# A change to a kernel

A Trainium2 kernel in raw Bass. Each change is traced through the code before it is run; then its result is given, and at the end why.

## The inputs

From the reference program:

~~~python
D_MODEL = 1024
BATCH = 1
SEQ = 512
DEPTH = 1
HEAD_DIM = 64
RWKV_HEADS = D_MODEL // HEAD_DIM
RWKV_WIDTH = RWKV_HEADS * HEAD_DIM
DECAY_LORA = 64
AAA_LORA = 64
GATE_LORA = 160
RWKV_COLS = 3 * RWKV_WIDTH + DECAY_LORA + AAA_LORA + GATE_LORA
GN_EPS = 64e-5
ATTN_PAIRS = ((128, 1), (512, 4), (2048, 16))
ATTN_GROUPS = 3
ATTN_HEADS_PER_GROUP = 4
ATTN_HEADS = ATTN_GROUPS * ATTN_HEADS_PER_GROUP
ATTN_WIDTH = ATTN_HEADS * HEAD_DIM
N_BRANCHES = 2
IN_COLS = RWKV_COLS + 3 * ATTN_WIDTH + N_BRANCHES * D_MODEL
D_FF = 2816
RMS_EPS = 1e-6
NEG_INF = -1e30
DEPTH_2 = 2
CTX_LEN = 256
GRID_W = 64
Q_BLOCK = 128
ROPE_THETA = 10000.0
EPS = 1e-6
MLA_HEADS = 6
MLA_Q_RANK = 256
MLA_KV_RANK = 128
MLA_NOPE = 64
MLA_ROPE = 32
MLA_V = 64
MLA_WIDTH = MLA_HEADS * MLA_V
GQA_HEADS = 6
GQA_KV_HEADS = 2
GQA_HEAD_DIM = 64
GQA_WIDTH = GQA_HEADS * GQA_HEAD_DIM
CONV_CH = 256
CONV_K = 31
MIX_WIDTH = MLA_WIDTH + GQA_WIDTH + CONV_CH
L_MLA_KV = 0
L_MLA_KR = L_MLA_KV + MLA_KV_RANK
def setup_inputs(seed=0):
    out = dict(first_inputs(seed))
    for name, value in second_inputs(seed + 1).items():
        if name != "x":
            out[name + "_2"] = value
    return out
def setup_inputs(seed=0):
    import zlib
    import numpy as np
    out = dict(_drawn_inputs(seed))
    spreads = {}
    factors = {'b_gate': 4.732,
     'rwkv_w2': 8.0,
     'rwkv_a0': 5.392,
     'rwkv_ln_b': 8.0,
     'attn_q_norm': 8.0,
     'attn_k_norm': 8.0,
     'ctx_2': 7.542,
     'c_ctx_2': 2.899,
     'norm_w_2': 8.0,
     'b_mod_2': 6.935,
     'mla_q_norm_2': 8.0,
     'mla_w_uq_2': 3.855,
     'mla_kv_norm_2': 8.0,
     'gqa_q_norm_2': 8.0,
     'gqa_k_norm_2': 8.0,
     'conv_dw_b_2': 8.0,
     'conv_ln_w_2': 8.0,
     'conv_ln_b_2': 8.0,
     'conv_pw_b_2': 8.0}
    for name, (base, spread) in spreads.items():
        noise = np.random.default_rng([zlib.crc32(name.encode()), seed]).standard_normal(out[name].shape)
        drawn = base * np.exp(spread * noise) if base else spread * noise
        out[name] = __import__('jax').numpy.asarray(drawn.astype(out[name].dtype))
    for name, factor in factors.items():
        out[name] = (out[name] * factor).astype(out[name].dtype)
    return out
~~~

## The kernel

This version passes the check below. Parts that the changes do not touch are left out, as marked.

~~~python
from contextlib import ExitStack
import itertools
import numpy as np
import concourse.bass as bass
from concourse import mybir
F32 = mybir.dt.float32
F32R = mybir.dt.float32r
I32 = mybir.dt.int32
ACT = mybir.ActivationFunctionType
ALU = mybir.AluOpType
AX = mybir.AxisListType.X
P = 128
D = 1024
T = 512
TC = 256
TT = T + TC
KT = D // P
HD = 64
D_FF = 2816
# ... lines 20 to 34 left out
BLOCKS = T // P
# ... lines 36 to 38 left out
MLA_HEADS, MLA_NOPE, MLA_ROPE, MLA_V = 6, 64, 32, 64
MLA_Q_RANK, MLA_KV_RANK = 256, 128
GQA_HEADS, GQA_KV = 6, 2
CONV_CH, CONV_K = 256, 31
HALO = CONV_K // 2
Y_TILES = 8
KB = TT // P
# ... lines 46 to 50 left out
LORA_BLOCKS = 3
ROUND_ORDER = "SSSSS" + 12 * "M" + "S"
# ... lines 53 to 60 stand in the diff
    SMALL2_AT[step] = PW0
    PW0 += 2 if step[0] == "q" else 1
# ... lines 63 to 65 left out
    out, at = {}, 0
# ... lines 67 to 80 left out
COL = columns()
def rope_tables(dim):
    r = dim // 2
    half = r // 2
    freqs = (np.float32(ROPE_THETA) ** (-np.arange(half, dtype=np.float32) / np.float32(half))).astype(np.float32)
    t = np.arange(T)
    cos, sin, partner = np.zeros((dim, T), np.float32), np.zeros((dim, T), np.float32), np.zeros(dim, int)
    for d in range(dim):
        pos = (t // GRID_W if d < r else t % GRID_W).astype(np.float32)
        ang = pos * freqs[d % half]
        first = d % r < half
        cos[d] = np.cos(ang)
        sin[d] = np.sin(ang) * (-1 if first else 1)
        partner[d] = d + half if first else d - half
    return cos, sin, partner
def constant_arrays():
    p = np.arange(P)[:, None]
    f = np.arange(P)[None, :]
    eye = np.eye(P, dtype=np.float32)
    ones = np.ones((P, P), np.float32)
    heads = (p // HD == f // HD).astype(np.float32)
    s = p % HD
    c = np.arange(CHUNK)[None, :]
    before = (s < c).astype(np.float32)
    upto = (s <= c).astype(np.float32)
    after = (s > c).astype(np.float32)
# ... lines 107 to 122 left out
    first = np.concatenate([square[:, 3 * P:], scan, masks], 1)
    cos, sin, partner = rope_tables(MLA_ROPE)
# ... lines 125 to 128 left out
    kr = np.concatenate([sin, sin, cos, cos], 0)
    cos, sin, partner = rope_tables(HD)
    swap = np.zeros((P, P), np.float32)
# ... lines 132 to 134 left out
    second = np.concatenate([mla, kr, np.concatenate([cos, cos], 0), swap, np.concatenate([sin, sin], 0)], 1)
    return square[:, :3 * P], first, levels, second
EARLY = 6
# ... lines 138 to 144 left out
SC = {"mla": 0, "kr": TT, "cos": TT + T, "swap": TT + 2 * T, "total": TT + 2 * T + P}
# ... lines 146 to 151 left out
        self.index = {n: k for k, n in enumerate(self.names)}
        assert len(self.index) == len(self.names)
        counter.total += len(self.names) * times
    def at(self, name, i=0):
        return self.sem, self.base + self.index[name] + 1 + i * len(self.names)
    def before(self, name, i):
        assert self.base + self.index[name] + 1 > len(self.names), "a wait below one"
        return self.sem, self.base + self.index[name] + 1 - len(self.names) + i * len(self.names)
    def last(self):
        return self.sem, self.base + len(self.names) * self.times
    def inc(self, name):
        assert self.names[self.next % len(self.names)] == name, (self.names[self.next % len(self.names)], name)
        self.next += 1
        return self.sem, 1
class Stage:
    def __init__(self, k, blocks, pe=(), act=(), dve=(), times=1):
        self.k, self.b0, self.times = k, k.blocks, times
        self.entry = {"pe": (k.pe.sem, k.pe.total), "act": (k.act.sem, k.act.total), "dve": (k.dve.sem, k.dve.total)}
        self.pe, self.act, self.dve = Steps(k.pe, pe, times), Steps(k.act, act, times), Steps(k.dve, dve, times)
        k.blocks += blocks * times
    def enter(self, eng, mine):
        for name, (sem, count) in self.entry.items():
            if count:
                eng.wait_ge(sem, count)
        if mine != "pe" and self.b0:
            eng.wait_ge(self.k.blocks_used, self.b0)
def block_kernel(nc, xT, ctxT, vec, square, first, levels, trig, lora, wstream, outT):
    nblocks = wstream.shape[0]
    with ExitStack() as ctx:
        sem = lambda name: ctx.enter_context(nc.semaphore(name))
        class K:
            pe, act, dve = Counter(sem("tensor_steps")), Counter(sem("scalar_steps")), Counter(sem("vector_steps"))
            blocks_used = sem("blocks_used")
# ... lines 185 to 195 left out
        at = [-(-nc.sbuf_base // 64) * 64]
# ... lines 197 to 204 left out
        VEC = fixed("VEC", [P, COL["total"]])
        SQC = fixed("SQC", [P, 3 * P])
# ... lines 207 to 209 left out
        at[0] = max(at[0], shared_at + 4 * SC["total"])
        TRIG = nc.alloc_sbuf_tensor_at("TRIG", [P, SC["total"]], F32, offset=shared_at)
        EPS, TABLE = fixed("EPS", [P, 2]), fixed("TABLE", [P, 2])
# ... lines 213 to 218 left out
        at[0] = -(-at[0] // 64) * 64
# ... lines 220 to 232 left out
        psum = [ctx.enter_context(nc.psum_tensor(f"psum{i}", [P, 2, 512], F32)) for i in range(4)]
        bank = [psum[i // 2][:, i % 2, :] for i in range(8)]
        two_banks = [psum[i][:, :, :].rearrange("p a n -> p (a n)") for i in range(4)]
        col = lambda name, i=0, rows=slice(0, P): VEC[rows, bass.ds(COL[name] + i, 1)]
        eye, ones, heads = SQC[:, 0:P], SQC[:, P:2 * P], SQC[:, 2 * P:3 * P]
        HALVES = slice(0, UNITS // 2 * P), slice(UNITS // 2 * P, UNITS * P)
        def round_block(act, q, i=0, nb=0):
            act.wait_ge(raw_full[q % 2], 16 * (q // 2 + 1) + i * (8 * nb))
            if q >= 2:
                act.wait_ge(k.blocks_used, q - 1 + i * nb)
            for z, half in enumerate(HALVES):
                if q == 0 and z == 1:
                    act.wait_ge(second_in, 16)
                act.activation(WHI[:, q % 2, half], RAW[:, q % 2, half], ACT.Copy).then_inc(rounded, 1)
        def tile_of(t, slot, u, m=P):
            return t[:, slot, u * P:u * P + m]
        def product(pe, out, slot, units, hi, lo, last, ready=None, second=None):
            mm = None
            for n, (u, kt) in enumerate(units):
                first, end = n == 0, n == len(units) - 1
                if ready:
                    ready(kt)
                if second and u == UNITS // 2:
                    pe.wait_ge(*second)
                pe.matmul(out, tile_of(WHI, slot, u), hi(kt), start=first and last[0], stop=False)
                pe.matmul(out, tile_of(WHI, slot, u), lo(kt), start=False, stop=False)
                mm = pe.matmul(out, tile_of(WLO, slot, u), hi(kt), start=False, stop=end and last[1])
            return mm
        WHOLE = (True, True)
        def block_ready(pe, q, i=0, nb=0):
            pe.wait_ge(split, 2 * (q + 1) + i * (2 * nb))
# ... lines 264 to 266 left out
        def block_out(eng, q, i=0, nb=0):
            eng.wait_ge(k.blocks_used, q + 1 + i * nb)
# ... lines 269 to 293 left out
            dve.tensor_copy(ROOTN[:, 0:w], out[:, 0:w]).then_inc(*st.dve.inc("first"))
            dve.wait_ge(*st.dve.at("first"))
            dve.tensor_tensor(ROOTN[:, 0:w], ROOTN[:, 0:w], out[:, 2 * KB:2 * KB + w], ALU.add).then_inc(*st.dve.inc("both"))
# ... lines 297 to 619 left out
        PER_LAYER = MODS // LAYERS
# ... lines 621 to 655 left out
        ALLK = [(u, u) for u in range(KT)]
        PRO_BLOCKS = LORA_BLOCKS + STREAMED
        def paired_blocks(pe, b0, parts):
            block_ready(pe, b0)
            block_ready(pe, b0 + 1)
            for t in range(KT):
                for g, (norm, hi, lo, outs) in enumerate(parts):
                    pe.wait_ge(*norm.dve.at(f"lo{g}_{t}"))
                    for q in range(2):
                        mm = product(pe, outs[q], (b0 + q) % 2, [(t, t)], hi, lo, (t == 0, t == KT - 1))
                        if t == KT - 1 and g == len(parts) - 1:
                            mm.then_inc(k.blocks_used, 1)
# ... lines 668 to 1198 left out
        att_at.at = after_yh
        YBHI, YBLO = att_at("YBHI", [P, AT_TILES, T], F32R), att_at("YBLO", [P, AT_TILES, T], F32R)
        after_yb = att_at.at
        att_at.at = after_pairs
        SQA, VCH, RNA = (att_at(n, [P, 2, T]) for n in ("SQA", "VCH", "RNA"))
        att_at.at = after_pairs
# ... lines 1205 to 1212 left out
        att_at.at = pbuf_at
# ... lines 1214 to 1326 left out
        NU = len(UNITS_AT)
# ... lines 1328 to 1535 left out
        SIN = place("SIN", [P, T], xc_at - 4 * T)
# ... lines 1537 to 1547 left out
        def merge_tensor(pe, st):
            A, V = st.act, st.dve
            before = {6: att.act.at(f"u{NU - 1}"), 7: att.dve.at(f"pa{EARLY - 1}")}
# ... lines 1551 to 1560 left out
        def merge_scalar(act, st):
            A, V = st.act, st.dve
            before = {"ga": "pa7"}
            for b, (q, n) in enumerate(merge_blocks()):
# ... lines 1565 to 1568 left out
                if b and q[0] == "g":
# ... lines 1570 to 1573 left out
                    act.activation(G0[:, :] if q == "ga" else second_gate(n), bank[merge_bank(q, n)], ACT.Sigmoid,
                                   bias=col("b_gate", n + (KT if q == "gb" else 0))).then_inc(*A.inc(f"{q}{n}"))
# ... lines 1576 to 1599 left out
        def out_tensor(pe, f):
# ... lines 1601 to 1603 left out
            for t in range(KT):
# ... lines 1605 to 1607 left out
                product(pe, bank[4 + t % 2], (st.b0 + t) % 2, [(n, n) for n in MERGE_ORDER], lambda t: MHI[:, t, :],
                        lambda t: MLO[:, t, :], WHOLE, None if t else merged).then_inc(k.blocks_used, 1)
# ... lines 1610 to 1617 left out
        def out_vector(dve, f):
            st = f.pre
            st.enter(dve, "dve")
            for t in range(KT):
                block_out(dve, st.b0 + t)
                dve.tensor_tensor(X[:, t, :], bank[4 + t % 2], X[:, t, :], ALU.add).then_inc(*st.dve.inc(f"x{t}"))
                gained_vector(dve, f, t)
                added_vector(dve, f, t)
        class Layer:
            def __init__(self, l):
# ... lines 1628 to 1631 left out
                self.gain = Stage(k, 0, (), (), ("gain",))
                self.norm = Norm(HFB, *[
                    ((lambda t, src=src: src[:, t, :]), n, (lambda t, at=at, n=n: H2HI[:, t, at:at + n]),
# ... lines 1635 to 1646 stand in the diff
                self.heads = Stage(k, 1, pe, act, dve)
                self.rest = Stage(k, 0, (), (), ["zero"])
                self.sources = [(X, T)] if self.last else [(X, T), (XC, TC)]
# ... lines 1650 to 1669 stand in the diff
                            dve += [f"ri {name}"]
                            if name == "mq":
                                dve += ["f mq0", "f mq1", "lo mq"]
                                act += ["hi mq"]
# ... lines 1674 to 1676 left out
                        elif kind == "swap":
                            dve += [f"{n} {name}" for n in ("cos", "sin", "rope")]
                            act += [f"ctx {name}"] if name == "gk" or not self.last else []
                        else:
                            dve += ["gv tokens"]
                    if tile == "kr":
# ... lines 1683 to 1688 stand in the diff
                act = ["kn0", "kn1", "silu0", "silu1", "kn2", "kn3", "hi", "kn4", "kn5", "hi6", "hi7"]
                dve = ["ri", "normed", "q0", "q1", "q2", "kr0", "kr1", "kr2", "q3", "kr3", "kr4", "kr5", "lo", "q4", "q5", "y6", "y7", "lo6", "lo7"]
# ... lines 1691 to 1694 left out
            def heads_steps(self):
# ... lines 1696 to 1698 left out
                def scored(j):
                    parts = ("l", "h") if us[2 * j][3] < BLOCKS else ("h",)
# ... lines 1701 to 1705 left out
                for j in range(n):
                    low = us[2 * j][3] < BLOCKS
                    parts = ("l", "h") if low else ("h",)
# ... lines 1709 to 1719 left out
        H2HI, H2LO = sa("H2HI", [P, KT, TT], F32R), sa("H2LO", [P, KT, TT], F32R)
        after_h2 = sa.at
        KAG, VAG = sa("KAG", [P, TT]), sa("VAG", [P, KB, GQA_KV, HD])
        QAG = sa("QAG", [P, GQA_HEADS // GQA_KV, TT])
        gates_at = sa.at
        GATES = sa("GATES", [P, Y_TILES, TT])
        CW = HALO + T + HALO + TC + HALO
        SPAN = T + HALO + TC
        cin_at = sa.at
        CIN = sa("CIN", [P, 2, CW + 3])
        cacc_at = sa.at
        CACC = sa("CACC", [P, 2, SPAN + 1])
# ... lines 1732 to 1736 left out
        RW, SQ2, RN = sa("RW", [P, 4, TT]), sa("SQ2", [P, 2, TT]), sa("RN", [P, 2, TT])
# ... lines 1738 to 1751 left out
        def gain_vector(dve, L):
            st = L.gain
            st.enter(dve, "dve")
            for c in range(2):
                at = L.l * MOD_TILES + KT
                ins = dve.scalar_tensor_tensor(out=MG[:, :, c:c + 1], in0=MOD[:, at:at + KT, c:c + 1], scalar=1.0,
                                               in1=VEC[:, COL[f"norm{L.l}"]:COL[f"norm{L.l}"] + KT].rearrange("p (t o) -> p t o", o=1),
                                               op0=ALU.add, op1=ALU.mult)
# ... lines 1760 to 1783 stand in the diff
                    if kind == "sum":
                        i = NORM_AT[name]
# ... lines 1786 to 1832 stand in the diff
                    if kind == "sum":
                        i = NORM_AT[name]
                        t0 = Layer.NORMED[i][1][0]
                        act.wait_ge(*S.at(s))
                        if i >= 2:
# ... lines 1838 to 1845 stand in the diff
                            act.wait_ge(*V.at("f mq1"))
                            act.activation(CQHI[:, :, 0:w], RW[:, 0:2, 0:w], ACT.Copy).then_inc(*A.inc("hi mq"))
                        if name == "mkv":
                            act.wait_ge(*V.at("f mkv"))
                            act.activation(CKHI[:, 0:w], RW[:, 2, 0:w], ACT.Copy).then_inc(*A.inc("hi mkv"))
                    elif kind == "swap" and (name == "gk" or not L.last):
                        tile_at = Layer.NORMED[NORM_AT[name]][1][0]
# ... lines 1853 to 1858 stand in the diff
            l = L.l
            st.enter(dve, "dve")
            if L.l == 0:
# ... lines 1862 to 1873 stand in the diff
                    w = L.tokens(tiles_of[0])
                    rn = RN[:, i % 2, :]
                    if kind == "sum":
                        dve.wait_ge(*A.at(f"sd {name}"))
                        dve.reciprocal(rn[:, 0:w], rn[:, 0:w]).then_inc(*V.inc(f"ri {name}"))
                        dve.wait_ge(*V.at(f"ri {name}"))
                        for m, tt in enumerate(tiles_of):
                            rw = RW[:, tt % 4, 0:w]
                            gain = col(f"mla_q{l}", m) if name == "mq" else col(f"mla_kv{l}") if name == "mkv" else col(f"gqa_{name[1]}{l}")
                            dve.scalar_tensor_tensor(out=rw, in0=rw, scalar=gain, in1=rn[:, 0:w], op0=ALU.mult, op1=ALU.mult)\
                               .then_inc(*V.inc(f"f mq{m}" if name == "mq" else f"f {name}"))
# ... lines 1885 to 1889 left out
                    else:
                        rw = RW[:, tiles_of[0] % 4, 0:T]
                        dst = KAG[:, 0:T] if name == "gk" else QAG[:, int(name[2]), 0:T]
# ... lines 1893 to 1899 stand in the diff
                    lo, up = slice(0, HD), slice(HD, P)
                    trig_of = lambda s: TRIG[s, SC["kr"]:SC["kr"] + T]
                    dve.wait_ge(*A.at(f"copy{t}"))
                    dve.tensor_tensor(KR[up, 0:T], RW[lo, t % 4, 0:T], trig_of(lo), ALU.mult).then_inc(*V.inc("kr sin"))
                    dve.tensor_tensor(RW[up, t % 4, 0:T], RW[up, t % 4, 0:T], trig_of(up), ALU.mult).then_inc(*V.inc("kr cos"))
                    dve.wait_ge(*V.at("kr cos"))
                    dve.tensor_tensor(KR[up, 0:T], KR[up, 0:T], RW[up, t % 4, 0:T], ALU.add).then_inc(*V.inc("kr rope"))
                    dve.tensor_copy(KR[up, T:], RW[up, t % 4, T:]).then_inc(*V.inc("kr ctx"))
                if tile in ("cg0", "cg1"):
                    dve.wait_ge(*A.at(f"copy{t}"))
                    dve.wait_ge(*V.at("pads"))
                    for at, n, _ in L.parts_of(t):
# ... lines 1912 to 1999 stand in the diff
        def conv_sum(pe, L, src, b0, placed):
            for m, (at, n, place_at) in enumerate(conv_parts(L)):
                for i in range(2):
# ... lines 2003 to 2009 stand in the diff
                pe.sem_inc(k.blocks_used)
            def ready(at):
                if at % UNITS == 0:
                    block_ready(pe, st.b0 + at // UNITS)
                return (st.b0 + at // UNITS) % 2, at % UNITS
# ... lines 2015 to 2027 stand in the diff
                mm.then_inc(*S.inc(f"kn{h}"))
            for kind, h in SMALL2:
# ... lines 2030 to 2041 left out
        def small_scalar(act, L):
# ... lines 2043 to 2045 left out
            cp = conv_parts(L)
            def key(h):
                act.wait_ge(*S.at(f"kn{h}"))
                for at, w, b in ((0, T, 4), (T, TC, 6)):
                    ins = act.activation(KAM[0:MLA_NOPE, h, at:at + w], bank[b + h % 2][0:MLA_NOPE, 0:w], ACT.Copy)
                ins.then_inc(*A.inc(f"kn{h}"))
# ... lines 2052 to 2054 left out
            for i in range(2):
                for at, n, place_at in cp:
                    ins = act.activation(RW[:, i, at:at + n], CACC[:, i, place_at:place_at + n], ACT.Silu,
                                         scale=col(f"cln_w{l}", i), bias=col(f"cln_b{l}", i))
# ... lines 2059 to 2063 left out
            act.activation(CHI2[:, :, 0:L.width], RW[:, 0:2, 0:L.width], ACT.Copy).then_inc(*A.inc("hi"))
# ... lines 2065 to 2067 left out
            for i in range(2):
                act.wait_ge(*V.at(f"y{6 + i}"))
                act.activation(YHI[:, 6 + i, 0:L.width], YC[:, i, 0:L.width], ACT.Copy).then_inc(*A.inc(f"hi{6 + i}"))
            round_block(act, L.out.b0)
        def small_vector(dve, L):
# ... lines 2073 to 2075 left out
            cp = conv_parts(L)
            def queries(*hs):
                for h in hs:
                    dve.wait_ge(*S.at(f"q{h}"))
                    for at, w in L.parts:
                        ins = dve.tensor_tensor(QAM[:, h, at:at + w], bank[1 - h % 2 + (2 if at else 0)][:, 0:w],
                                                TRIG[:, SC["mla"] + at:SC["mla"] + at + w], ALU.mult)
                    ins.then_inc(*V.inc(f"q{h}"))
# ... lines 2084 to 2090 stand in the diff
                c = CACC[:, :, place_at:place_at + n]
                ins = dve.tensor_tensor(c, c, two_of(RN[:, 0, at:at + n]), ALU.mult)
# ... lines 2093 to 2123 left out
        def heads_tensor(pe, L):
# ... lines 2125 to 2177 left out
            def head_values():
                small, slot, nv = L.small, st.b0 % 2, MLA_HEADS * MLA_V
# ... lines 2180 to 2379 left out
        def _(sp):
# ... lines 2381 to 2395 left out
            for t0, t1 in RESULTS:
                sp.wait_ge(*final.dve.at(f"out{t1 - 1}"))
                sp.dma_start(outT[:, t0:t1, :], OUT[:, t0:t1, :]).then_inc(out_done, 16)
            sp.wait_ge(out_done, len(RESULTS) * 16)
        @block.gpsimd
        def _(pool):
            pool.memset(EPS[:, 0:1], RMS_EPS).then_inc(filled, 1)
            pool.memset(EPS[:, 1:2], GN_EPS).then_inc(filled, 1)
            for s in range(2):
                for z, half in enumerate(HALVES):
                    pool.wait_ge(rounded, 2 * s + z + 1)
                    pool.tensor_tensor(WLO[:, s, half], RAW[:, s, half], WHI[:, s, half].bitcast(F32), ALU.subtract).then_inc(split, 1)
            with pool.Fori(1, nblocks // 2) as i:
                for s in range(2):
                    for z, half in enumerate(HALVES):
                        pool.wait_ge(rounded, i * 4 + (2 * s + z + 1))
                        pool.tensor_tensor(WLO[:, s, half], RAW[:, s, half], WHI[:, s, half].bitcast(F32), ALU.subtract).then_inc(split, 1)
        @block.tensor
        def _(pe):
# ... lines 2415 to 2422 left out
            ffn_tensor(pe, ffn2)
            pe.wait_ge(trig_in, 16)
# ... lines 2425 to 2431 stand in the diff
            final_tensor(pe, final)
        @block.scalar
        def _(act):
# ... lines 2435 to 2437 left out
            act.activation(CS[:, :, :], c2, ACT.Silu).then_inc(*cond.act.inc("silu"))
            act.wait_ge(*cond.act.at("silu"))
            act.activation(CHL[:, :, 0:2], CS[:, :, :], ACT.Copy).then_inc(*cond.act.inc("hi"))
# ... lines 2441 to 2456 left out
            ffn_scalar(act, ffn2)
            act.wait_ge(ctx_in, 16)
# ... lines 2459 to 2465 stand in the diff
            final_scalar(act, final)
        @block.vector
        def _(dve):
            dve.wait_ge(vec_in, 16)
            dve.wait_ge(*cond.act.at("hi"))
            dve.tensor_tensor(CHL[:, :, 2:4], CS[:, :, :], CHL[:, :, 0:2].bitcast(F32), ALU.subtract).then_inc(*cond.dve.inc("lo"))
# ... lines 2472 to 2486 left out
            dve.wait_ge(ctx_in, 16)
            for L in layers:
# ... lines 2489 to 2495 stand in the diff
            final_vector(dve, final)
        return k
# ... lines 2498 to 2520 left out
def stream(a):
    def ffn(n):
        w = a[f"ffn{n}_w_in"][0]
        gate, up, down = blocks_of(w[:, :D_FF]), blocks_of(w[:, D_FF:]), blocks_of(a[f"ffn{n}_w_out"][0])
# ... lines 2525 to 2560 left out
def second_layer(a, l):
    w = a["w_in_2"][l]
    cut = np.cumsum([0, MLA_Q_RANK, MLA_KV_RANK, MLA_ROPE, GQA_KV * HD, GQA_KV * HD, GQA_HEADS * HD, 2 * CONV_CH, D])
    mq, mkv, kr, gk, gv, gq, conv, gate = (w[:, cut[i]:cut[i + 1]] for i in range(8))
    partner = rope_tables(MLA_ROPE)[2]
    kr = np.concatenate([kr[:, partner]] * 2 + [kr] * 2, 1)
    def heads_in_order(m, axis):
        return np.concatenate([np.take(m, range(h * HD, (h + 1) * HD), axis) for h in GQA_ORDER], axis)
    g0, g1 = MLA_HEADS * MLA_V, MLA_HEADS * MLA_V + GQA_HEADS * HD
# ... lines 2570 to 2576 stand in the diff
    ukv = a["mla_w_ukv_2"][l].reshape(MLA_KV_RANK, MLA_HEADS, MLA_NOPE + MLA_V)
    small = []
    for kind, h in SMALL2:
        small += [uq[t * P:(t + 1) * P, h] for t in range(2)] if kind == "q" else [ukv[:, h, :MLA_NOPE]]
# ... lines 2581 to 2631 left out
def layout(a):
    square, first, levels, second = constant_arrays()
# ... lines 2634 to 2643 left out
    ins = [nc.dram_tensor(f"in_{name}", v.shape, mybir.dt.from_np(v.dtype), kind="ExternalInput").ap() for name, v in arrays.items()]
# ... lines 2645 to 2648 left out
~~~

## The check

Each version is built for the chip and then run in the instruction-level simulator with its race detector on. The run must end, and the outputs must be finite and agree with the reference within bounds. A version can fail by a data race, a semaphore race, a deadlock, NaN or inf, wrong values, a read of memory that it has not written, or a refusal by the build. The simulator fills memory that was never written with NaN and refuses most reads of bytes that still belong to an earlier tile.

## Change 1, to the kernel above

~~~diff
--- before.py
+++ after.py
@@ -53,8 +53,11 @@
 ATT_BLOCKS = 3 * (AT_TILES - 2)
 MERGE_BLOCKS = 4 * KT
 OUT_BLOCKS = KT
-WIN2 = ["mq0", "mq1", "mkv", "kr", "gk", "gv", "gq0", "gq1", "gq2", "ca0", "cg0", "ca1", "cg1"]
+WIN2 = ["ca0", "cg0", "ca1", "cg1", "mq0", "mq1", "mkv", "kr", "gk", "gv", "gq0", "gq1", "gq2"]
 GATE2_BLOCKS = Y_TILES
+FRONT2 = len(WIN2) + GATE2_BLOCKS
+TAPS_AFTER = {2: (0, 7), 3: (0, 8), 4: (0, 8), 5: (0, 8), 13: (1, 6), 14: (1, 6), 15: (1, 6), 16: (1, 6), 17: (1, 7)}
+MEAN_AFTER, VAR_AFTER = 18, 19
 SMALL2 = [(kind, int(h)) for kind, h in (s.split() for s in "q 0,kn 0,kn 1,q 1,kn 2,kn 3,q 2,q 3,kn 4,kn 5,q 4,q 5".split(","))]
 SMALL2_AT, PW0 = {}, 0
 for step in SMALL2:
@@ -1635,12 +1638,7 @@
                      (lambda t, at=at, n=n: H2LO[:, t, at:at + n]), (lambda t, c=c: MG[:, t, c:c + 1]),
                      (lambda t, c=c: MOD[:, l0 + t, c:c + 1])) for c, (src, at, n) in enumerate(((X, 0, T), (XC, T, TC)))])
                 pe, act, dve = self.win_steps()
-                self.win = Stage(k, len(WIN2), pe, act, dve)
-                self.gate = Stage(k, 2, (), ("gate0", "gate1"), (), GATE2_BLOCKS // 2 - 1)
-                self.taps = Stage(k, 0, (), (), ["first0", "first1"])
-                self.tap = Stage(k, 0, (), (), ["tap0", "tap1"], CONV_K - 2)
-                self.tap_out = Stage(k, 0, (), (), ["conv0", "conv1"])
-                self.turn = Stage(k, 2, ("mean", "var"), ("gate6", "sq", "sd", "gate7"), ("dev",))
+                self.win = Stage(k, FRONT2, pe, act, dve)
                 pe, act, dve = self.small_steps()
                 self.small = Stage(k, SMALL2_BLOCKS, pe, act, dve)
                 pe, act, dve = self.heads_steps()
@@ -1650,20 +1648,27 @@
                 self.out = Stage(k, 2, (), [f"{n}{z}" for z in range(2) for n in ("sq", "cq")[:len(self.parts)]],
                                  [f"{n}{z}" for z in range(2) for n in ("a", "b")[:len(self.parts)] + ("x", "c")[:len(self.parts)]], KT // 2)
             def parts_of(self, t):
-                return [(0, T, t % 2)] + ([(T, TC, 2 + t % 2)] if not self.last or WIN2[t] in ("mkv", "kr", "gk", "gv") else [])
+                if self.last and (t >= len(WIN2) or WIN2[t] not in ("mkv", "kr", "gk", "gv")):
+                    return [(0, T, bank[t % 2])]
+                return [(0, T, bank[t % 2]), (T, TC, bank[2 + t][:, 0:TC] if t < 2 else bank[2][:, t % 2 * TC:(t % 2 + 1) * TC])]
             def tokens(self, t):
                 return sum(n for _, n, _ in self.parts_of(t))
-            NORMED = (("mq", (0, 1)), ("mkv", (2,)), ("gk", (4,)), ("gq0", (6,)), ("gq1", (7,)), ("gq2", (8,)))
+            NORMED = (("mq", (4, 5)), ("mkv", (6,)), ("gk", (8,)), ("gq0", (10,)), ("gq1", (11,)), ("gq2", (12,)))
             def win_plan(self):
-                return {2: ["sum mq"], 3: ["sum mkv"], 5: ["sum gk"], 6: ["gv tokens", "swap gk"], 7: ["sum gq0"],
-                        8: ["swap gq0", "sum gq1"], 9: ["swap gq1", "sum gq2"], 11: ["swap gq2"]}
+                return {6: ["sum mq"], 7: ["sum mkv"], 9: ["sum gk"], 10: ["gv tokens"], 11: ["swap gk", "sum gq0"],
+                        12: ["sum gq1"], 13: ["swap gq0", "sum gq2"], 14: ["swap gq1"], 15: ["swap gq2"]}
             def win_steps(self):
-                pe = [s for t in range(len(WIN2)) for s in self.win_plan().get(t, ())]
+                pe = []
                 act, dve = [], ["pads"]
-                norm_of = {ts[-1]: name for name, ts in self.NORMED}
-                for t, tile in enumerate(WIN2):
-                    act += [f"copy{t}"] + ([f"sq{t}"] if tile not in ("kr", "gv", "ca0", "cg0", "ca1", "cg1") else [])
+                taken = [0, 0]
+                for t in range(FRONT2):
+                    tile = WIN2[t] if t < len(WIN2) else None
+                    if tile:
+                        act += [f"copy{t}"] + ([f"sq{t}"] if tile not in ("kr", "gv", "ca0", "cg0", "ca1", "cg1") else [])
+                    else:
+                        act += [f"gate{t - len(WIN2)}"]
                     for s in self.win_plan().get(t, ()):
+                        pe += [s]
                         kind, name = s.split(" ")
                         if kind == "sum":
                             act += [f"sd {name}"]
@@ -1683,6 +1688,18 @@
                         dve += ["kr sin", "kr cos", "kr rope", "kr ctx"]
                     if tile in ("cg0", "cg1"):
                         dve += [tile]
+                    if t in TAPS_AFTER:
+                        i, n = TAPS_AFTER[t]
+                        dve += [f"tap{i}_{s}" for s in range(taken[i], taken[i] + n)]
+                        taken[i] += n
+                    if t == MEAN_AFTER:
+                        pe += ["mean"]
+                        dve += ["dev"]
+                        act += ["csq"]
+                    if t == VAR_AFTER:
+                        pe += ["var"]
+                        act += ["csd"]
+                assert taken == [CONV_K, CONV_K]
                 return pe, act, dve
             def small_steps(self):
                 pe = [f"{kind}{h}" for kind, h in SMALL2] + ["pw0", "pw1"]
@@ -1760,24 +1777,25 @@
             ins.then_inc(*st.dve.inc("gain"))
             dve.wait_ge(*st.dve.at("gain"))
         NORM_AT = {name: n for n, (name, _) in enumerate(Layer.NORMED)}
-        SQ_SLOT = {0: 0, 1: 1, 2: 0, 4: 1, 6: 0, 7: 1, 8: 0}
+        SQ_SLOT = {4: 0, 5: 1, 6: 0, 8: 1, 10: 0, 11: 1, 12: 0}
+        sum_bank = lambda at: bank[5 if at else 4]
         def win_tensor(pe, L):
             st = L.win
             A, V, S = st.act, st.dve, st.pe
             tokens_of = lambda at, n: (lambda u: H2HI[:, u, at:at + n], lambda u: H2LO[:, u, at:at + n])
-            paired = [(at, n, b) for at, n, b in L.parts_of(0)]
-            paired_blocks(pe, st.b0, [(L.norm.st, *tokens_of(at, n), (bank[b][:, 0:n], bank[b + 1][:, 0:n])) for at, n, b in paired])
-            for t in range(len(WIN2)):
+            paired_blocks(pe, st.b0, [(L.norm.st, *tokens_of(at, n), (out[:, 0:n], second[:, 0:n]))
+                                      for (at, n, out), (_, _, second) in zip(L.parts_of(0), L.parts_of(1))])
+            for t in range(FRONT2):
                 if t >= 2:
-                    pe.wait_ge(*A.at(f"copy{t - 2}"))
-                    if f"sq{t - 2}" in A.index:
-                        pe.wait_ge(*A.at(f"sq{t - 2}"))
-                if t >= 2:
+                    before = t - 2
+                    pe.wait_ge(*A.at(f"copy{before}" if before < len(WIN2) else f"gate{before - len(WIN2)}"))
+                    if f"sq{before}" in A.index:
+                        pe.wait_ge(*A.at(f"sq{before}"))
                     second = half_ready(pe, st.b0 + t)
-                    for at, n, b in L.parts_of(t):
+                    for at, n, out in L.parts_of(t):
                         if at:
                             pe.wait_ge(*L.norm.st.dve.at(f"lo1_{KT - 1}"))
-                        mm = product(pe, bank[b][:, 0:n], (st.b0 + t) % 2, ALLK, *tokens_of(at, n), WHOLE, None, None if at else second)
+                        mm = product(pe, out[:, 0:n], (st.b0 + t) % 2, ALLK, *tokens_of(at, n), WHOLE, None, None if at else second)
                     mm.then_inc(k.blocks_used, 1)
                 for s in L.win_plan().get(t, ()):
                     kind, name = s.split(" ")
@@ -1786,47 +1804,61 @@
                         tiles_of = Layer.NORMED[i][1]
                         if i:
                             pe.wait_ge(*A.at(f"sd {Layer.NORMED[i - 1][0]}"))
+                        if name == "gq0":
+                            pe.wait_ge(*V.at("gv tokens"))
                         pe.wait_ge(*A.at(f"sq{tiles_of[-1]}"))
-                        for at, n, b in L.parts_of(tiles_of[0]):
+                        for at, n, _ in L.parts_of(tiles_of[0]):
                             for m, tt in enumerate(tiles_of):
-                                mm = pe.matmul(bank[4 + b // 2][:, 0:n], ones if name in ("mq", "mkv") else heads,
+                                mm = pe.matmul(sum_bank(at)[:, 0:n], ones if name in ("mq", "mkv") else heads,
                                                SQ2[:, SQ_SLOT[tt], at:at + n], start=m == 0, stop=m == len(tiles_of) - 1)
                     elif kind == "swap":
                         tile = Layer.NORMED[NORM_AT[name]][1][0]
                         pe.wait_ge(*V.at(f"f {name}"))
-                        pe.wait_ge(*V.at("gv tokens" if name == "gk" else f"sin {Layer.NORMED[NORM_AT[name] - 1][0]}"))
-                        mm = pe.matmul(bank[6], TRIG[:, SC["swap"]:SC["swap"] + P], RW[:, tile % 4, 0:T], start=True, stop=True)
+                        if name == "gk":
+                            pe.wait_ge(*A.at("copy1"))
+                        else:
+                            pe.wait_ge(*V.at(f"sin {Layer.NORMED[NORM_AT[name] - 1][0]}"))
+                        mm = pe.matmul(bank[3], TRIG[:, SC["swap"]:SC["swap"] + P], RW[:, tile % 4, 0:T], start=True, stop=True)
                     else:
-                        pe.wait_ge(*A.at("copy5"))
+                        pe.wait_ge(*A.at("copy9"))
+                        pe.wait_ge(*A.at("sd gk"))
                         for b in range(KB):
-                            mm = pe.transpose(two_banks[3][:, b * P:(b + 1) * P], RW[:, 5 % 4, b * P:(b + 1) * P], eye)
+                            mm = pe.transpose(two_banks[2][:, b * P:(b + 1) * P], RW[:, 9 % 4, b * P:(b + 1) * P], eye)
                     mm.then_inc(*S.inc(s))
-        RW_LAST = {0: ("dve", "lo mq"), 1: ("dve", "lo mq"), 2: ("dve", "lo mkv"), 3: ("dve", "kr ctx"), 4: ("act", "ctx gk"),
-                   5: ("pe", "gv tokens"), 6: ("dve", "rope gq0"), 7: ("dve", "rope gq1"), 8: ("dve", "rope gq2")}
+                if t == MEAN_AFTER:
+                    pe.wait_ge(*V.at(f"tap1_{CONV_K - 1}"))
+                    conv_sum(pe, L, CACC, 4, True).then_inc(*S.inc("mean"))
+                if t == VAR_AFTER:
+                    pe.wait_ge(*A.at("csq"))
+                    conv_sum(pe, L, SQ2, 6, False).then_inc(*S.inc("var"))
+        RW_LAST = {0: "cg0", 1: "cg0", 2: "cg1", 3: "cg1", 4: "lo mq", 5: "lo mq", 6: "lo mkv", 7: "kr ctx", 8: "rope gk"}
         def win_scalar(act, L):
             st = L.win
             A, V, S = st.act, st.dve, st.pe
+            cp = conv_parts(L)
             st.enter(act, "act")
-            for t, tile in enumerate(WIN2):
+            for t in range(FRONT2):
                 block_out(act, st.b0 + t)
                 round_block(act, st.b0 + t + 2)
-                if t >= 4:
-                    eng, name = RW_LAST[t - 4]
-                    act.wait_ge(*{"dve": V, "pe": S, "act": A}[eng].at(name))
-                    if t - 4 in (6, 7, 8) and not L.last:
-                        act.wait_ge(*A.at(f"ctx {WIN2[t - 4]}"))
-                    if t - 4 == 4:
-                        act.wait_ge(*V.at("rope gk"))
-                for at, n, b in L.parts_of(t):
-                    ins = act.activation(RW[:, t % 4, at:at + n], bank[b][:, 0:n], ACT.Sigmoid if tile in ("cg0", "cg1") else ACT.Copy)
-                ins.then_inc(*A.inc(f"copy{t}"))
+                if t >= len(WIN2):
+                    for at, n, out in L.parts_of(t):
+                        ins = act.activation(GATES[:, t - len(WIN2), at:at + n], out[:, 0:n], ACT.Silu)
+                    ins.then_inc(*A.inc(f"gate{t - len(WIN2)}"))
+                else:
+                    if t >= 4:
+                        act.wait_ge(*V.at(RW_LAST[t - 4]))
+                        if WIN2[t - 4] == "gk":
+                            act.wait_ge(*A.at("ctx gk"))
+                    for at, n, out in L.parts_of(t):
+                        ins = act.activation(RW[:, t % 4, at:at + n], out[:, 0:n], ACT.Sigmoid if WIN2[t] in ("cg0", "cg1") else ACT.Copy)
+                    ins.then_inc(*A.inc(f"copy{t}"))
                 if t in SQ_SLOT:
                     before = [u for u in range(t) if SQ_SLOT.get(u) == SQ_SLOT[t]]
                     if before:
                         name = [nm for nm, ts in Layer.NORMED if before[-1] in ts][0]
                         act.wait_ge(*S.at(f"sum {name}"))
-                    for at, n, b in L.parts_of(t):
-                        ins = act.activation(SQ2[:, SQ_SLOT[t], at:at + n], bank[b][:, 0:n], ACT.Square)
+                    for at, n, out in L.parts_of(t):
+                        ins = act.activation(SQ2[:, SQ_SLOT[t], at:at + n], out[:, 0:n], ACT.Square)
                     ins.then_inc(*A.inc(f"sq{t}"))
                 for s in L.win_plan().get(t, ()):
                     kind, name = s.split(" ")
@@ -1838,8 +1870,8 @@
                             prev = Layer.NORMED[i - 2][0]
                             act.wait_ge(*V.at(f"rope {prev}" if prev[0] == "g" else f"lo {prev}"))
                         size = {"mq": MLA_Q_RANK, "mkv": MLA_KV_RANK}.get(name, HD)
-                        for at, n, b in L.parts_of(t0):
-                            ins = act.activation(RN[:, i % 2, at:at + n], bank[4 + b // 2][:, 0:n], ACT.Sqrt, scale=1.0 / size, bias=EPS[:, 0:1])
+                        for at, n, _ in L.parts_of(t0):
+                            ins = act.activation(RN[:, i % 2, at:at + n], sum_bank(at)[:, 0:n], ACT.Sqrt, scale=1.0 / size, bias=EPS[:, 0:1])
                         ins.then_inc(*A.inc(f"sd {name}"))
                         w = L.tokens(t0)
                         if name == "mq":
@@ -1853,6 +1885,16 @@
                         act.wait_ge(*V.at(f"f {name}"))
                         dst = KAG[:, T:] if name == "gk" else QAG[:, int(name[2]), T:]
                         act.activation(dst, RW[:, tile_at % 4, T:], ACT.Copy).then_inc(*A.inc(f"ctx {name}"))
+                if t == MEAN_AFTER:
+                    act.wait_ge(*V.at("dev"))
+                    for at, n, place_at in cp:
+                        ins = act.activation(SQ2[:, :, at:at + n], CACC[:, :, place_at:place_at + n], ACT.Square)
+                    ins.then_inc(*A.inc("csq"))
+                if t == VAR_AFTER:
+                    act.wait_ge(*S.at("var"))
+                    for m, (at, n, _) in enumerate(cp):
+                        ins = act.activation(RN[:, 0, at:at + n], bank[6 + m][:, 0:n], ACT.Sqrt, scale=1.0 / CONV_CH, bias=EPS[:, 0:1])
+                    ins.then_inc(*A.inc("csd"))
         def win_vector(dve, L):
             st = L.win
             A, V, S = st.act, st.dve, st.pe
@@ -1862,12 +1904,30 @@
                 dve.wait_ge(trig_in, 16)
                 dve.wait_ge(sin_in, 16)
             dve.memset(CIN[:, :, :], 0.0).then_inc(*V.inc("pads"))
-            for t, tile in enumerate(WIN2):
+            taken = [0, 0]
+            span = T if L.last else SPAN
+            acc = [two_banks[3][:, 0:span], bank[7][:, 0:span] if L.last else two_banks[2][:, 0:span]]
+            def taps(i, n):
+                for s in range(taken[i], taken[i] + n):
+                    weight = col(f"dw_w{l}", i * CONV_K + s)
+                    if s == 0:
+                        dve.wait_ge(*V.at(f"cg{i}"))
+                        if i:
+                            dve.wait_ge(*A.at("sd gq2"))
+                        ins = dve.tensor_scalar(acc[i], CIN[:, i, 0:span], weight, col(f"dw_b{l}", i), ALU.mult, ALU.add)
+                    else:
+                        dve.wait_ge(*V.at(f"tap{i}_{s - 1}"))
+                        ins = dve.scalar_tensor_tensor(out=acc[i] if s < CONV_K - 1 else CACC[:, i, 0:span], in0=CIN[:, i, s:s + span],
+                                                       scalar=weight, in1=acc[i], op0=ALU.mult, op1=ALU.add)
+                    ins.then_inc(*V.inc(f"tap{i}_{s}"))
+                taken[i] += n
+            for t in range(FRONT2):
+                tile = WIN2[t] if t < len(WIN2) else None
                 for s in L.win_plan().get(t, ()):
                     kind, name = s.split(" ")
                     if kind == "tokens" or s == "gv tokens":
                         dve.wait_ge(*S.at(s))
-                        dve.tensor_copy(VAG[:, :, :, :].rearrange("p b g n -> p (b g n)"), two_banks[3][:, 0:TT]).then_inc(*V.inc(s))
+                        dve.tensor_copy(VAG[:, :, :, :].rearrange("p b g n -> p (b g n)"), two_banks[2][:, 0:TT]).then_inc(*V.inc(s))
                         continue
                     i = NORM_AT[name]
                     tiles_of = Layer.NORMED[i][1]
@@ -1893,7 +1953,7 @@
                         dve.wait_ge(*V.at(f"f {name}"))
                         dve.tensor_tensor(dst, rw, TRIG[:, SC["cos"]:SC["cos"] + T], ALU.mult).then_inc(*V.inc(f"cos {name}"))
                         dve.wait_ge(*S.at(s))
-                        dve.tensor_tensor(rn[:, 0:T], bank[6], SIN[:, :], ALU.mult).then_inc(*V.inc(f"sin {name}"))
+                        dve.tensor_tensor(rn[:, 0:T], bank[3], SIN[:, :], ALU.mult).then_inc(*V.inc(f"sin {name}"))
                         dve.wait_ge(*V.at(f"sin {name}"))
                         dve.tensor_tensor(dst, dst, rn[:, 0:T], ALU.add).then_inc(*V.inc(f"rope {name}"))
                 if tile == "kr":
@@ -1912,88 +1972,14 @@
                         to = HALO + at + (HALO if at else 0)
                         ins = dve.tensor_tensor(CIN[:, int(tile[2]), to:to + n], RW[:, (t - 1) % 4, at:at + n], RW[:, t % 4, at:at + n], ALU.mult)
                     ins.then_inc(*V.inc(tile))
-        def gate_tensor(pe, L):
-            st, E = L.gate, L.turn
-            tokens_of = lambda at, w: (lambda u: H2HI[:, u, at:at + w], lambda u: H2LO[:, u, at:at + w])
-            with pe.Fori(0, GATE2_BLOCKS // 2 - 1) as i:
-                for n in range(2):
-                    pe.wait_ge(*st.act.before(f"gate{n}", i))
-                    block_ready(pe, st.b0 + n, i, 2)
-                    for at, w in L.parts:
-                        mm = product(pe, bank[1 - n + (2 if at else 0)][:, 0:w], (st.b0 + n) % 2, ALLK, *tokens_of(at, w), WHOLE)
-                    mm.then_inc(k.blocks_used, 1)
-            pe.wait_ge(*st.act.at("gate0", GATE2_BLOCKS // 2 - 2))
-            block_ready(pe, E.b0)
-            for at, w in L.parts:
-                mm = product(pe, bank[1 + (2 if at else 0)][:, 0:w], E.b0 % 2, ALLK, *tokens_of(at, w), WHOLE)
-            mm.then_inc(k.blocks_used, 1)
-            pe.wait_ge(*L.tap_out.dve.at("conv1"))
-            conv_sum(pe, L, CACC, 4, True).then_inc(*E.pe.inc("mean"))
-            pe.wait_ge(*st.act.at("gate1", GATE2_BLOCKS // 2 - 2))
-            block_ready(pe, E.b0 + 1)
-            half = KT // 2 if L.last else KT
-            mm = product(pe, bank[0], (E.b0 + 1) % 2, ALLK[:half], *tokens_of(0, T), (True, not L.last))
-            pe.wait_ge(*E.act.at("sq"))
-            conv_sum(pe, L, SQ2, 6, False).then_inc(*E.pe.inc("var"))
-            if L.last:
-                mm = product(pe, bank[0], (E.b0 + 1) % 2, ALLK[half:], *tokens_of(0, T), (False, True))
-            else:
-                mm = product(pe, bank[2][:, 0:TC], (E.b0 + 1) % 2, ALLK, *tokens_of(T, TC), WHOLE)
-            mm.then_inc(k.blocks_used, 1)
-        def gate_scalar(act, L):
-            st, E = L.gate, L.turn
-            cp = conv_parts(L)
-            st.enter(act, "act")
-            def gate(tile, b):
-                for at, w in L.parts:
-                    ins = act.activation(GATES[:, tile, at:at + w], bank[b + (2 if at else 0)][:, 0:w], ACT.Silu)
-                return ins
-            with act.Fori(0, GATE2_BLOCKS // 2 - 1) as i:
-                for n in range(2):
-                    block_out(act, st.b0 + n, i, 2)
-                    round_block(act, st.b0 + n + 2, i, 2)
-                    gate(i * 2 + n, 1 - n).then_inc(*st.act.inc(f"gate{n}"))
-            block_out(act, E.b0)
-            round_block(act, E.b0 + 2)
-            gate(GATE2_BLOCKS - 2, 1).then_inc(*E.act.inc("gate6"))
-            act.wait_ge(*E.dve.at("dev"))
-            for at, n, place_at in cp:
-                ins = act.activation(SQ2[:, :, at:at + n], CACC[:, :, place_at:place_at + n], ACT.Square)
-            ins.then_inc(*E.act.inc("sq"))
-            act.wait_ge(*E.pe.at("var"))
-            for m, (at, n, _) in enumerate(cp):
-                ins = act.activation(RN[:, 0, at:at + n], bank[6 + m][:, 0:n], ACT.Sqrt, scale=1.0 / CONV_CH, bias=EPS[:, 0:1])
-            ins.then_inc(*E.act.inc("sd"))
-            block_out(act, E.b0 + 1)
-            round_block(act, E.b0 + 3)
-            gate(GATE2_BLOCKS - 1, 0).then_inc(*E.act.inc("gate7"))
-        def taps_vector(dve, L):
-            l, V = L.l, L.taps.dve
-            span = T if L.last else SPAN
-            acc = [two_banks[2 + i][:, 0:span] for i in range(2)]
-            dve.wait_ge(*L.win.dve.at("cg1"))
-            for i in range(2):
-                dve.tensor_scalar(acc[i], CIN[:, i, 0:span], col(f"dw_w{l}", i * CONV_K), col(f"dw_b{l}", i), ALU.mult, ALU.add)\
-                   .then_inc(*V.inc(f"first{i}"))
-            V = L.tap.dve
-            with dve.Fori(0, CONV_K - 2) as s:
-                for i in range(2):
-                    dve.wait_ge(*V.before(f"tap{i}", s))
-                    dve.scalar_tensor_tensor(out=acc[i], in0=CIN[:, i, bass.ds(s + 1, span)],
-                                             scalar=col(f"dw_w{l}", s + (i * CONV_K + 1)), in1=acc[i],
-                                             op0=ALU.mult, op1=ALU.add).then_inc(*V.inc(f"tap{i}"))
-            V = L.tap_out.dve
-            for i in range(2):
-                dve.wait_ge(*L.tap.dve.at(f"tap{i}", CONV_K - 3))
-                dve.scalar_tensor_tensor(out=CACC[:, i, 0:span], in0=CIN[:, i, CONV_K - 1:CONV_K - 1 + span],
-                                         scalar=col(f"dw_w{l}", (i + 1) * CONV_K - 1), in1=acc[i],
-                                         op0=ALU.mult, op1=ALU.add).then_inc(*V.inc(f"conv{i}"))
-            E = L.turn
-            dve.wait_ge(*E.pe.at("mean"))
-            for m, (at, n, place_at) in enumerate(conv_parts(L)):
-                c = CACC[:, :, place_at:place_at + n]
-                ins = dve.scalar_tensor_tensor(out=c, in0=two_of(bank[4 + m][:, 0:n]), scalar=-1.0 / CONV_CH, in1=c, op0=ALU.mult, op1=ALU.add)
-            ins.then_inc(*E.dve.inc("dev"))
+                if t in TAPS_AFTER:
+                    taps(*TAPS_AFTER[t])
+                if t == MEAN_AFTER:
+                    dve.wait_ge(*S.at("mean"))
+                    for m, (at, n, place_at) in enumerate(conv_parts(L)):
+                        c = CACC[:, :, place_at:place_at + n]
+                        ins = dve.scalar_tensor_tensor(out=c, in0=two_of(bank[4 + m][:, 0:n]), scalar=-1.0 / CONV_CH, in1=c, op0=ALU.mult, op1=ALU.add)
+                    ins.then_inc(*V.inc("dev"))
         def conv_parts(L):
             return [(0, T, 0)] if L.last else [(0, T, 0), (T, TC, T + HALO)]
         two_of = lambda t: t.rearrange("p (o n) -> p o n", o=1).to_broadcast([P, 2, t.shape[1]])
@@ -2003,7 +1989,7 @@
                     mm = pe.matmul(bank[b0 + m][:, 0:n], ones, src[:, i, (place_at if placed else at):][:, 0:n], start=i == 0, stop=i == 1)
             return mm
         def small_tensor(pe, L):
-            st, E = L.small, L.turn
+            st, E = L.small, L.win
             A, V, S = st.act, st.dve, st.pe
             def used(name):
                 pe.wait_ge(*S.at(name))
@@ -2015,13 +2001,15 @@
             def query(h):
                 slot, u = ready(SMALL2_AT["q", h])
                 pe.wait_ge(*(V.at(f"q{h - 2}") if h >= 2 else E.act.at(f"gate{6 + h}")))
+                if h == 0:
+                    pe.wait_ge(*E.dve.at("rope gq2"))
                 for at, w in L.parts:
                     mm = product(pe, bank[1 - h % 2 + (2 if at else 0)][:, 0:w], slot, [(u + t, t) for t in range(2)],
                                  lambda t: CQHI[:, t, at:at + w], lambda t: CQLO[:, t, at:at + w], WHOLE)
                 mm.then_inc(*S.inc(f"q{h}"))
             def key(h):
                 slot, u = ready(SMALL2_AT["kn", h])
-                pe.wait_ge(*(A.at(f"kn{h - 2}") if h >= 2 else E.act.at("sd")))
+                pe.wait_ge(*(A.at(f"kn{h - 2}") if h >= 2 else E.act.at("csd")))
                 for at, w in ((0, T), (T, TC)):
                     mm = product(pe, bank[4 + h % 2 + (2 if at else 0)][:, 0:w], slot, [(u, 0)],
                                  lambda t: CKHI[:, at:at + w], lambda t: CKLO[:, at:at + w], WHOLE)
@@ -2084,7 +2072,7 @@
             def rotated(*hs):
                 for h in hs:
                     dve.tensor_copy(KAM[up, h, :], KR[up, :]).then_inc(*V.inc(f"kr{h}"))
-            dve.wait_ge(*L.turn.act.at("sd"))
+            dve.wait_ge(*L.win.act.at("csd"))
             dve.reciprocal(RN[:, 0, 0:L.width], RN[:, 0, 0:L.width]).then_inc(*V.inc("ri"))
             dve.wait_ge(*V.at("ri"))
             for m, (at, n, place_at) in enumerate(cp):
@@ -2425,7 +2413,6 @@
             for n, L in enumerate(layers):
                 norm_tensor(pe, L.norm, layers[n - 1].out if n else ffn2.down)
                 win_tensor(pe, L)
-                gate_tensor(pe, L)
                 small_tensor(pe, L)
                 heads_tensor(pe, L)
                 out2_tensor(pe, L)
@@ -2459,7 +2446,6 @@
             for L in layers:
                 norm_scalar(act, L.norm)
                 win_scalar(act, L)
-                gate_scalar(act, L)
                 small_scalar(act, L)
                 heads_scalar(act, L)
                 out2_scalar(act, L)
@@ -2489,7 +2475,6 @@
                 gain_vector(dve, L)
                 norm_vector(dve, L.norm)
                 win_vector(dve, L)
-                taps_vector(dve, L)
                 small_vector(dve, L)
                 heads_vector(dve, L)
                 out2_vector(dve, L)
@@ -2570,7 +2555,7 @@
     gate = np.concatenate([gate[:, :g0], heads_in_order(gate[:, g0:g1], 1), gate[:, g1:]], 1)
     a0, a1, c0, c1 = (conv[:, i * P:(i + 1) * P] for i in range(4))
     out = []
-    for m in (mq, mkv, kr, gk, gv, heads_in_order(gq, 1), a0, c0, a1, c1):
+    for m in (a0, c0, a1, c1, mq, mkv, kr, gk, gv, heads_in_order(gq, 1)):
         out += blocks_of(m)
     uq = a["mla_w_uq_2"][l].reshape(MLA_Q_RANK, MLA_HEADS, MLA_NOPE + MLA_ROPE)
     uq = np.concatenate([uq, uq[:, :, MLA_NOPE:][:, :, partner]], 2)
~~~

### Trace

1. Hunks in order.
- Constants: `WIN2` puts the conv tiles first (ca0=0, cg0=1, ca1=2, cg1=3, mq0=4 ... gq2=12). `FRONT2`=21; `TAPS_AFTER`, `MEAN_AFTER`=18 and `VAR_AFTER`=19 are new.
- `Layer`: the stages gate, taps, tap, tap_out and turn fold into `win` with 21 blocks.
- `parts_of` returns APs: main `bank[t % 2]`; context in banks 2 and 3 for t<2, then halves of `bank[2]`. `NORMED`, `win_plan` and `win_steps` are renumbered.
- `win_tensor`: sums in banks 4/5, swap in bank 3, gv transposes in banks 4/5, mean in 4/5, var in 6/7.
- `win_scalar`: new `RW_LAST`, gates, csq, csd. `win_vector`: unrolled taps, accumulators in banks 6/7 and 4/5 (6 and 7 in the last layer), dev.
- `small_*`: the waits become gate6/gate7, csd and rope gq2. Call sites are removed. The weight order in `second_layer` changes.

2. Weights and blocks. `(a0, c0, a1, c1, mq, mkv, kr, gk, gv, gq)` gives 1+1+1+1+2+1+1+1+1+3 = 13 blocks, the order of `WIN2`. Old total: 13+6+2 = 21; new total: 21. The parity of later slots does not move. At trip t ScalarE rounds block t+2, so PE's block 19 is rounded at trip 17 and block 20 at trip 18.

3. Builder order asserts. DVE steps per t are plan, kr, cg, taps, dev; `win_vector` emits the same order after `pads`. ACT steps are copy/sq or gate, plan, csq, csd; the code is the same. PE gets plan, mean, var. Tap counts are 7+8+8+8 = 31 and 6·4+7 = 31, so `taken == [CONV_K, CONV_K]` holds.

4. RW slots, t % 4. Tiles 4 and 5 land in slots 0 and 1, which `RW[:, 0:2, 0:w]` reads for mq; tile 6 lands in slot 2, read as `RW[:, 2, 0:w]`. Overwrites: copy4 and copy5 wait `cg0`, copy6 and copy7 `cg1`, copy8 and copy9 `lo mq`, copy10 `lo mkv`, copy11 `kr ctx`. For copy12, does PE still read slot 0 for swap gk? `rope gk` follows `sin gk`, which waited on the swap, and `ctx gk` is waited for separately. Every slot has its last reader covered.

5. SQ2 slots. sq6 (slot 0) waits sum mq, which PE issues after product 6 and which needs only sq5. sq8 waits sum mq, sq10 sum mkv, sq11 sum gk, sq12 sum gq0. Each sum comes at or before the writer's trip, and none needs the waiting square. csq follows sd gq2, hence the last sum.

6. RN. gk waits lo mq, gq0 lo mkv, gq1 rope gk (DVE trip 11, needed at 12). gq2 waits rope gq0 in trip 13; DVE executes swap gq0 before sum gq2 there, and PE issues the swap first. No cycle. csd writes RN[:, 0] after var, after csq, after dev, a DVE count beyond rope gq1.

7. Banks 4/5. The gv transposes wait `sd gk`; sum gq0 waits `gv tokens`. Tap 0 of channel 1 waits `sd gq2`, the last reader of the sums. Mean waits `tap1_30`, whose last tap writes CACC. Dev reads banks 4/5, and the small keys wait `csd`, which follows dev.

8. Banks 6/7. Could DVE's acc0 at trip 2 meet an earlier user? `st.enter(dve, "dve")` waits for the entry counts of all three engines, norm included. Var waits csq, long after tap0_30, and the keys wait csd. In the last layer acc1 is bank 7, and var uses bank 6 alone.

9. Bank 3. Context of tile 1 is read by copy1, and swap gk waits `copy1`. Each later swap waits the previous `sin`. Query 0 writes banks 1 and 3: gate6 and `rope gq2` close both. Query 1 writes banks 0 and 2 after gate7, a count that contains gate6.

10. Bank 2. Tile 2's context goes to columns 0:256, tile 3's to 256:512. PE at tile 3 waits copy1, not copy2. May PE write half 1 while ScalarE copies half 0? No semaphore orders them. The bytes are disjoint, and tile 2's group is already complete when ScalarE starts, so `first_mm` at tile 3 cannot break an open accumulation: the Trainium skill says it clears bits, not data, over the bank. The paired tiles 0 and 1, whose groups are open together, have separate banks 2 and 3. Byte values are therefore safe.

11. The same pair as a bank collision: the Trainium skill says a TensorE write and a ScalarE read in one bank and quadrant collide if simultaneous. Do they overlap in time? Tile t's main product (24 matmuls of 512 columns, about 5 µs warm) precedes its context product. ScalarE, once tile t−1 is out, needs two roundings of 512, then copies of 512 and 256, then squares: about 3.5 µs. For t−1=6, the square also waits sum mq, which PE issues before tile 7, so it starts early. The long `hi mq` comes after the reads of tile 6 and hides under tile 7's 8 µs. Overlap in time is unlikely, but only timing keeps the two apart; this stays the open risk.

12. Deadlock through DVE. Taps at trips 2..5 delay `f mq1`, so ScalarE may sit at `hi mq` in trip 6; PE then stops at tile 9 waiting copy7, while DVE's trip 6 needs sd mq, already issued at ScalarE trip 6. At trip 18 ScalarE waits dev, dev waits mean, mean waits tap1_30 from DVE trip 17; PE has left product 18 by then. At trip 19 var waits csq. All progress.

13. Conv data. cg0 and cg1 wait `pads` and their own copy; tap 0 waits `cg{i}`; tap s waits tap s−1. CIN reads end at 30+span, as in the removed loop. The last tap writes CACC from the PSUM accumulator. At most one PSUM input per tap and fp32 outputs keep each legal. Dev takes the PSUM mean and CACC, also one PSUM input.

14. Removed waits. `st.enter` of the gate stage guarded GATES; ScalarE's win enter still guards against the previous layer. The overlays around `gates_at` and `cacc_at` are left out, so an overlap with a buffer live during win cannot be checked. CACC and the mq/mkv/kr results were already live together.

15. Weighing. Slots, counts, step order and bank handovers close. The riskiest new access is the write of one half of bank 2 beside the read of the other. Disjoint columns and the wait on `copy{t-2}` close it byte by byte, while the bank-level clash is kept apart by timing only. The forecast is a pass, with a PSUM bank conflict as the main alternative.

Verdict before the run: it passes the check (chance of passing: 63 in 100).

### Result

The version failed with a data race.

~~~text
PsumBankConflict: PSUM bank conflict (core 0): PE WRITE(psum1) and the earlier Activation READ(psum1) both use PSUM bank 2, partitions 0-31, and nothing orders them: the earlier instruction is Activation instruction #1157 and engine PE is only synchronized with Activation instructions through #1153.
Prior Instruction I-11407 : ACT Activation out=[dt.float32@RW_202_set+2048:[[3072, 128], [1, 256]]] in=[dt.float32@psum1_set:[[1024, 128], [1, 256]], 0, 1, 0] func=ActivationFunctionType.Copy  update:S[scalar_steps]++1
Current Instruction I-4895 :  PE Matmult wait:S[vector_steps]>=882 out=[dt.float32@psum1_set+256:[[1024, 128], [1, 256]]] in=[dt.float32r@H2HI_189_set+512:[[6144, 128], [1, 256]], dt.float32r@WHI_51_set:[[2048, 128], [1, 128]]] start_tensor_calc=True stop_tensor_calc=False tile_size=(128, 128) tile_position=(0, 0) 
~~~

## Trying a fix

Step 11 found this: I-4895 writes tile 3's context at psum1+256 while Activation #1157 copies tile 2's context from bank 2 into RW+2048, with PE synchronized only through #1153. Each context product from tile 2 on must wait for tile t-1's last bank read.

~~~diff
--- before.py
+++ after.py
@@ -1796,4 +1796,8 @@
                         if at:
                             pe.wait_ge(*L.norm.st.dve.at(f"lo1_{KT - 1}"))
+                            prev = t - 1
+                            pe.wait_ge(*A.at(f"copy{prev}" if prev < len(WIN2) else f"gate{prev - len(WIN2)}"))
+                            if f"sq{prev}" in A.index:
+                                pe.wait_ge(*A.at(f"sq{prev}"))
                         mm = product(pe, out[:, 0:n], (st.b0 + t) % 2, ALLK, *tokens_of(at, n), WHOLE, None, None if at else second)
                     mm.then_inc(k.blocks_used, 1)
~~~

The waits cover the copy or gate and the square of tile t-1, so no ScalarE read of bank 2 remains when PE writes its other half. The main product still runs ahead. The new risk is a cycle, yet copy12 needs only swap gk of trip 11, the squares need sums of trip t-1 or earlier, and gate5 precedes the wait for dev. No counter step is added. A pass is likely; a clash in the left-out overlays could still show. Chance of passing: 84 in 100.

The patched version passed the check.

The run confirms that the added waits close the conflict and deadlock nothing; the patched version was not run on a chip. This cures the fault. It gives up the overlap of a context product with ScalarE's reads of the previous tile. The cause's "must wait" is false for tile 2: tile 1's context is in bank 3. It is false for tile 6 of the last layer too, where tile 5 has no context. So is "copy12 needs only swap gk": `copy12` also waits `ctx gk`. No second place shows.

## Why change 1 failed

The Trainium skill's PSUM page decides the case: two engines must be kept apart by bank × quadrant, not by address. Before the change, `2 + t % 2` alternated the context between banks 2 and 3, so the waits on `copy{t - 2}` and, where there is one, `sq{t - 2}` covered the last read of the bank about to be written.

A chip is exposed too: if the accesses coincide, that page gives `PSUM_COLLISION`, status 1004 and wrong reads. Whether they coincide was not run.

The trace in hindsight. Step 11 went wrong, and step 15 carried it. Step 10 had the exact pair and said "No semaphore orders them"; step 11 then set an estimate of microseconds against the missing order and called overlap "unlikely". An unordered pair in one bank and quadrant is what the check's race detector refuses.

The estimate was also incomplete. Before copy2, ScalarE runs `round_block(act, st.b0 + t + 2)`, which begins with `act.wait_ge(raw_full[q % 2], ...)`. A late weight load for block 4 delays the read of tile 2, while PE already has the weights of tile 3, rounded at trip 1. The estimate also leaves out the hold that step 12 names: `hi mq` waits `f mq1`, which DVE reaches only after the taps of trips 2 to 5, while PE needs `copy6`, `sq6` and `sd mq`, but not `hi mq`, to write tile 8's context beside tile 7's. So not even timing is sure to hold the two apart.

Step 15's "disjoint columns" close only the question of overlapping bytes, not the bank question. Step 10's "Byte values are therefore safe" goes too far: the PSUM page has colliding reads return wrong data at disjoint columns as well. Step 9's handover of bank 3 holds, and the patched version keeps it. Step 12's conclusion that all engines progress holds.

To carry over. When a change packs two double-buffered tiles into halves of one PSUM bank, check that each write is ordered after every other engine's last access to that bank and quadrant. That includes the read of the previous tile, not only of the tile two back. Disjoint columns and a time estimate do not replace that order.
